# A change to a kernel

A Trainium2 kernel in Tile. Each change is traced through the code before it is run; then its result is given, and at the end why.

## The inputs

From the reference program:

~~~python
D_MODEL = 1024
BATCH = 1
SEQ = 256
DEPTH = 2
HEAD_DIM = 64
ROPE_THETA = 500000.0
ROT_DIM = HEAD_DIM // 4
BLOCK = 128
EPS = 1e-6
NEG = -1e30
DILATED_PATTERNS = ((128, 1), (512, 4), (2048, 16))
A_HEADS_PER_GROUP = 4
A_HEADS = A_HEADS_PER_GROUP * len(DILATED_PATTERNS)
A_WIDTH = A_HEADS * HEAD_DIM
A_OUT = A_HEADS_PER_GROUP * HEAD_DIM
B_HEADS = 4
B_QK_WIDTH = B_HEADS * 2 * HEAD_DIM
B_V_DIM = 2 * HEAD_DIM
B_V_WIDTH = B_HEADS * B_V_DIM
POOL_WINDOWS = (2, 4, 8, 16)
C_GROUPS = len(POOL_WINDOWS)
C_GROUP_DIM = 128
C_WIDTH = C_GROUPS * C_GROUP_DIM
N_BRANCH = 3
OFF_QA = 0
OFF_KA = OFF_QA + A_WIDTH
OFF_VA = OFF_KA + A_WIDTH
OFF_QB = OFF_VA + A_WIDTH
OFF_KB = OFF_QB + B_QK_WIDTH
OFF_VB = OFF_KB + B_QK_WIDTH
OFF_C = OFF_VB + B_V_WIDTH
OFF_G = OFF_C + C_WIDTH
IN_COLS = OFF_G + N_BRANCH * D_MODEL
D_FF = 3584
N_EXPERTS = 8
TOP_K = 2
N_DENSE = (DEPTH + 1) // 2
N_MOE = DEPTH // 2
kernel_name = "hybrid_dilated_diff_pool_moe_block"
~~~

The reference program's inputs, by name, type and shape:

~~~text
x: float32 [1, 256, 1024]
positions: int32 [1, 256]
norm1_g: float32 [2, 1024]
w_in: float32 [2, 1024, 7424]
b_gate: float32 [2, 3, 1024]
diff_lambda: float32 [2, 4, 64]
diff_subln_g: float32 [2, 128]
pool_w: float32 [2, 4, 128, 128]
pool_scale: float32 [2, 512]
w_proj_a: float32 [2, 256, 1024]
w_proj_b: float32 [2, 512, 1024]
w_proj_c: float32 [2, 512, 1024]
w_out: float32 [2, 1024, 1024]
norm2_g: float32 [2, 1024]
ffn_w_gate: float32 [1, 1024, 3584]
ffn_w_up: float32 [1, 1024, 3584]
ffn_w_down: float32 [1, 3584, 1024]
moe_router: float32 [1, 1024, 8]
moe_w_gate: float32 [1, 8, 1024, 3584]
moe_w_up: float32 [1, 8, 1024, 3584]
moe_w_down: float32 [1, 8, 3584, 1024]
final_norm_g: float32 [1024]
~~~

## The kernel

This version passes the check below. Parts that the changes do not touch are left out, as marked.

~~~python
# ... lines 1 to 5 stand in the diff
from concourse import mybir
from concourse._compat import with_exitstack
F32 = mybir.dt.float32
F32R = mybir.dt.float32r
BF16 = mybir.dt.bfloat16
I32 = mybir.dt.int32
AF = mybir.ActivationFunctionType
OP = mybir.AluOpType
AX = mybir.AxisListType
T, DM, DEPTH, HD = 256, 1024, 2, 64
NT, KD = T // 128, DM // 128
EPS, NEG = 1e-6, -1e30
AH = 12
OFF_QA, OFF_KA, OFF_VA, OFF_QB, OFF_KB, OFF_VB, OFF_C, OFF_G = 0, 768, 1536, 2304, 2816, 3328, 3840, 4352
# ... lines 20 to 26 stand in the diff
PI = math.pi
def _constants():
    parts, off = [], {}
    def put(name, a):
        off[name] = (sum(p.shape[1] for p in parts), a.shape[1])
        parts.append(np.ascontiguousarray(a, dtype=np.float32))
    i = np.arange(128)
    put("ident", np.eye(128))
    q = np.arange(T)[:, None]
    k = np.arange(T)[None, :]
    for g, (w, d) in enumerate(DIL):
        ok = (q >= k) & ((q - k) % d == 0) & ((q - k) // d <= w // d)
        m = np.where(ok, 0.0, NEG)
        put(f"mask{g}", np.concatenate([m[:128, :128], m[128:]], axis=1))
    m = np.where(q >= k, 0.0, NEG)
    put("mask3", np.concatenate([m[:128, :128], m[128:]], axis=1))
    s = np.arange(T)[:, None]
    t = np.arange(T)[None, :]
    for g, w in enumerate(POOL_WINDOWS):
        cnt = np.minimum(t + 1, w).astype(np.float32)
        b = np.where((s <= t) & (s > t - w), np.float32(1) / cnt, np.float32(0)) - (s == t)
# ... lines 48 to 57 stand in the diff
def _two_pi_parts(n, bits):
    parts, rest = [], 2 * PI
    for _ in range(n):
        e = math.floor(math.log2(rest)) - bits + 1
        c = math.floor(rest / 2.0 ** e) * 2.0 ** e
        parts.append(c)
        rest -= c
    return parts + [rest]
class Cols:
    def __init__(self, pieces, per):
        self.pieces, self.per = pieces, per
    def at(self, k, i, n=128):
        return [a[:, k % self.per, i * n:(i + 1) * n] for a in self.pieces[k // self.per]]
    def dest(self, k, n, i):
        return [a[:, k % self.per:k % self.per + n, i * 128:(i + 1) * 128] for a in self.pieces[k // self.per]]
@with_exitstack
def trunk(ctx: ExitStack, tc: tile.TileContext, coff, cst, x, positions, norm1_g, w_in, b_gate, diff_lambda,
          diff_subln_g, pool_w, pool_scale, w_proj_a, w_proj_b, w_proj_c, w_out, norm2_g,
# ... lines 76 to 81 stand in the diff
    CAPS = {"tmp": 4, "P": 6, "PT": 3, "A": 2, "B": 2}
    AHEAD, AHEAD2 = 4, 3
    NRAW, NRAW2, NRAW3, NPAIR = 3, 5, 3, 3
    cp = ctx.enter_context(tc.tile_pool(name="const", bufs=1))
    wp = ctx.enter_context(tc.tile_pool(name="weights", bufs=1))
    sp = ctx.enter_context(tc.tile_pool(name="state", bufs=1))
    pp_cm = [tc.tile_pool(name="psum", bufs=4, space=bass.MemoryType.PSUM)]
# ... lines 89 to 91 left out
        return pp[0].tile([128, 512], F32, tag="acc", name="acc")
    def tmp():
        return pp[0].tile([128, 512], F32, tag="tmp", name="tmp")
    def gu():
        return pp[0].tile([128, 1024], F32, tag="gu", name="gu", bufs=2)
    plan, halves = [], []
    def by_tiles(src):
# ... lines 99 to 107 stand in the diff
        first.append(len(halves) - n // step)
    def use(src, fn):
        use_views([by_tiles(src)], fn)
    def use_group(srcs, fn):
        ids = []
        for s in srcs:
            use(s, None)
            ids += plan.pop()[1]
# ... lines 116 to 122 stand in the diff
    def pump(limit=1 << 30):
        while st["dma"] < min(len(raws), limit):
            u = st["dma"]
            ring = next((q for q in rings if q[3] < q[2]), None)
            if ring is None:
                return
            ring[3] += 1
            r = ring[0].tile([128, 2048], F32, tag=ring[1], name=ring[1], bufs=ring[2])
            o = 0
            for v in raws[u]:
                nk, c = v.shape[1], v.shape[2]
                rk = r[:, o:o + nk * c].rearrange("p (k c) -> p k c", k=nk)
                for a, b in ((0, 2), (2, 4)) if limit == 1 else ((0, nk),):
                    nc.sync.dma_start(rk[:, a:b], v[:, a:b])
# ... lines 137 to 149 stand in the diff
        while st["conv"] < min(upto, len(halves)):
            j = st["conv"]
            u, o, n = halves[j]
            c = raws[u][0].shape[2]
            convert_hi(j + 1)
            hi = conv_t[j]
# ... lines 156 to 170 stand in the diff
    def add_bg(name, gen, prio=5):
        it = [name, gen, prio, 0, None, {}, {}]
        bg.append(it)
        bg.sort(key=lambda t: t[2])
        advance(it)
    def advance(it):
# ... lines 177 to 180 left out
        except StopIteration:
            bg.remove(it)
    def allowed(it, rush=False):
        if it[4] is not None and not it[4]() or not rush and it[3] > st["half"]:
            return False
        return all(n + sum(o[5].get(k, 0) for o in bg if o is not it) <= CAPS[k] for k, n in it[6].items())
# ... lines 187 to 195 left out
    def finish_bg(name=""):
        while pending(name):
            it = next((it for it in bg if it[0].startswith(name) and allowed(it, True)), None)
            if it is None:
# ... lines 200 to 202 left out
    def ahead(j):
        return AHEAD if halves[j][2] == 1024 else AHEAD2
    def run_plan():
        for op in plan:
            if op[0] == "f":
                op[1](*op[2])
                continue
            js = [j for u in op[1] for j in range(first[u], first[u + 1] if u + 1 < len(first) else len(halves))]
            if op[0] == "w":
# ... lines 212 to 217 stand in the diff
                    convert(js[n] + 1)
                    return conv_t[js[n]]
                op[2](get, js[0])
# ... lines 221 to 227 stand in the diff
        PE.matmul(ps, xh, wl, start=start, stop=False)
        PE.matmul(ps, xh, wh, start=False, stop=False)
        PE.matmul(ps, xl, wh, start=False, stop=stop)
    def split(hi, lo, src, scale=None):
        split_hi(hi, src, scale)
        split_lo(hi, lo, src, scale)
    def split_hi(hi, src, scale):
        S.activation(hi, src, AF.Copy, scale=1.0 if scale is None else scale)
    def split_lo(hi, lo, src, scale):
        if scale is None:
            V.tensor_tensor(lo, src, hi.bitcast(F32), op=OP.subtract)
        else:
            V.scalar_tensor_tensor(lo, src, scale, hi.bitcast(F32), op0=OP.mult, op1=OP.subtract)
    def const(name, lo=0, hi=None):
        o, n = coff[name]
        return cst[:, o + lo:o + (n if hi is None else hi)]
    def load_const(name, pool=None):
        t = (pool or cp).tile([128, coff[name][1]], F32, tag=name, name=name)
        nc.sync.dma_start(t, const(name))
        return t
    xt = [sp.tile([128, DM], F32, tag=f"x{i}", name=f"x{i}") for i in range(NT)]
    def bcast(src, n, tag, bufs=1, pool=None):
        t = (pool or sp).tile([128, n], F32, tag=tag, name=tag, bufs=bufs)
        nc.sync.dma_start(t, bass.AP(tensor=src.tensor, offset=src.offset, ap=[[0, 128], [1, n]]))
        return t
    def gain(src):
        return bcast(src, DM, "gain")
    junk = cp.tile([128, 256], BF16, tag="junk", name="junk")
    V.memset(junk, 0.0)
    def warm(n):
        p = tmp()
        for _ in range(2 * n):
            PE.matmul(p[:, :256], junk[:, :128], junk, start=True, stop=True)
    def small(n, name, dt=F32, bufs=2):
        return sp.tile([128, n], dt, tag=name, name=name, bufs=bufs)
    def rsqrt(ssq, n, mean, mul=1.0, step=lambda: None):
        v = small(n, f"rv{n}")
        V.tensor_scalar(v, ssq[:, 0:n], -0.5 / mean, -0.5 * EPS, op0=OP.mult, op1=OP.add)
        step()
        r = small(n, f"rr{n}")
        V.tensor_scalar(r.bitcast(I32), v.bitcast(I32), -0.5, float(0x5f3759df - 2 ** 30 - 2 ** 22), op0=OP.mult, op1=OP.add)
        step()
        a = small(n, f"ra{n}")
        for it in range(3):
# ... lines 272 to 275 left out
            V.scalar_tensor_tensor(r, a, 1.5, r, op0=OP.add, op1=OP.mult)
# ... lines 277 to 280 left out
    def columns(src, name):
        t = small(KD, name, bufs=1)
        nc.sync.dma_start(t, src.rearrange("(k p) -> p k", p=128))
        return [t[:, k:k + 1] for k in range(KD)]
    def gained(i, n):
        if n == 0:
            st["y", i] = sp.tile([128, DM], F32, tag="nat", name="nat", bufs=2)
        c = slice(n * 512, (n + 1) * 512)
        V.tensor_tensor(st["y", i][:, c], xt[i][:, c], st["gb"][:, c], op=OP.mult)
    def add(i, n, ps):
        c = slice(n * 512, (n + 1) * 512)
        V.tensor_tensor(xt[i][:, c], xt[i][:, c], ps[n][i], op=OP.add)
    def squares(i, n):
# ... lines 294 to 296 left out
        S.activation(st["sq"], xt[i][:, n * 512:(n + 1) * 512], AF.Square,
                     accum_out=st["ssq"][:, n * 2 + i:n * 2 + i + 1])
    def inv_rms(step=lambda: None):
        q = st["ssq"]
        V.tensor_tensor(q[:, 0:2], q[:, 0:2], q[:, 2:4], op=OP.add)
# ... lines 302 to 305 left out
    def transposed(y, i, dst, k0, scale=None, bank=tmp):
        p = bank()
        for k in range(4):
            PE.transpose(p[:, k * 128:(k + 1) * 128], y[:, k * 128:(k + 1) * 128], ident)
        n = 1 if isinstance(scale, list) else min(4, dst.per)
        parts = []
        for k in range(0, 4, n):
            hi, lo = dst.dest(k0 + k, n, i)
            parts.append((hi, lo, p[:, k * 128:(k + n) * 128].rearrange("p (k t) -> p k t", k=n),
                          scale[k0 + k] if n == 1 else scale))
        for hi, lo, src, sc in parts:
            split_hi(hi, src, sc)
        for hi, lo, src, sc in parts:
            split_lo(hi, lo, src, sc)
    def new_hT():
        return Cols([[sp.tile([128, KD, T], F32R, tag=t, name=t) for t in ("hTh", "hTl")]], KD)
    def pieces(pool, tag, bufs, n):
        return Cols([[pool.tile([128, 2, T], F32R, tag=tag, name="cols", bufs=bufs) for _ in range(2)]
                     for _ in range(n // 2)], 2)
# ... lines 325 to 329 left out
    def last_group(ps, mm, route=False):
        def fn(get, j):
            hs = [get(n) for n in range(4)]
            convert(j + 5)
            for n in range(2):
                mm(0, n, hs)
            for n in range(2):
                add(0, n, ps)
                gained(0, n)
            convert(j + 6)
            mm(1, 0, hs)
            add(1, 0, ps)
            gained(1, 0)
            begin_T(0, raw=route)
            if route:
                for n in range(2):
                    squares(0, n)
                squares(1, 0)
                convert_hi(j + 7)
            else:
                convert(j + 7)
            mm(1, 1, hs)
            add(1, 1, ps)
            if route:
                rings.append([sp, "hTl", 1, 0])
                pump()
                convert(st["hi"])
                squares(1, 1)
                begin_T(1, halves=(0,), raw=True)
            else:
                gained(1, 1)
                convert(j + 8)
# ... lines 362 to 365 left out
    def first_group(ps, bank, start=False, func=None):
        def mm(i, hs, k, last=False):
            group_mm(ps[i], st["hT"], hs, k * 2, i, k == 0, last)
        def fn(get, j):
            if start:
                hs = [get(n) for n in range(2)]
                mm(0, hs, 0)
                begin_T(1, bank, raw=True, scale=g_cols)
                mm(1, hs, 0)
                hs = [get(n) for n in range(2, 4)]
                mm(0, hs, 2, True)
                convert(j + 5)
                for i in range(NT):
                    for n in range(2):
                        squares(i, n)
                mm(1, hs, 2, True)
            else:
                hs = [get(n) for n in range(3)]
                mm(0, hs, 0)
                hs += [get(3)]
                begin_T(1, bank)
                mm(0, hs[3:], 3, True)
                convert(j + 6)
                for i in range(NT):
                    for n in range(2):
                        squares(i, n)
                mm(1, hs, 0, True)
            if func is not None:
                table(func)
            if start:
                tables = rope_tables()
                inv_rms(lambda: next(tables))
                add_bg("tables", rest(tables), 0)
            else:
                inv_rms()
            convert(j + 9)
        return fn
    def group_mm(ps, hT, hs, k0, i, start, stop):
        k = k0
        nk = sum(h[0].shape[1] for h in hs)
        for hi, lo in hs:
# ... lines 407 to 461 left out
    def mixer(l):
        L = {}
        lam_init = 0.8 - 0.6 * math.exp(-0.3 * l)
        def mt(shape, tag, bufs=1, dt=F32):
# ... lines 466 to 493 left out
        def z_block(c, n, evac):
            state = {}
            def half(h, hi, lo):
# ... lines 497 to 499 left out
                nk = hi.shape[1]
                k0 = state.get("k", 0)
# ... lines 502 to 504 left out
            def fn(h, hi, lo):
                if "n" not in state:
                    half(0, hi, lo)
                else:
                    half(1, hi, lo)
                state["n"] = 1
                if state["k"] == KD:
                    evac([p[:, :n] for p in state["ps"]])
# ... lines 513 to 551 left out
        def ev_nat(key, w, c0=0):
# ... lines 553 to 584 left out
        def attn_a(h):
# ... lines 586 to 631 left out
            for i in range(NT):
                dst = L["oa"][:, i, h * 64:(h + 1) * 64]
                for g in range(3):
                    src = o[:, i * 192 + g * 64:i * 192 + (g + 1) * 64]
# ... lines 636 to 754 left out
        def proj(n, g, w, key, alloc, mid=None):
            state = {"k": 0}
            nk = w.shape[1] // 128
            def fn(h, hi, lo):
                if h == 0:
                    state["ps"] = [alloc(), alloc()]
                for i in range(NT):
                    for kk in range(hi.shape[1]):
                        k = state["k"] + kk
                        xh, xl = L[key].at(k, i)
                        mm3(state["ps"][i], xh, xl, hi[:, kk], lo[:, kk], k == 0, k == nk - 1)
                state["k"] += hi.shape[1]
                if state["k"] < nk:
                    if mid is not None:
                        mid[0](*mid[1:])
                    return
                for i in range(NT):
                    t = L["gate", n, g, i]
                    if g == 2:
                        if n == 0:
                            L["mix", i] = sp.tile([128, DM], F32, tag="nat", name="nat", bufs=2)
                        V.scalar_tensor_tensor(L["mix", i][:, n * 512:(n + 1) * 512], t, 1.0, state["ps"][i],
                                               op0=OP.add, op1=OP.mult)
                    else:
                        V.scalar_tensor_tensor(t, t, 1.0, state["ps"][i], op0=OP.add, op1=OP.mult)
                        mx = L["mix", i][:, n * 512:(n + 1) * 512]
                        V.tensor_tensor(mx, mx, t, op=OP.add)
# ... lines 782 to 836 left out
        def out_fn(kk, n):
            def fn(h, hi, lo):
                if kk == 0 and h == 0:
                    W[n] = [acc(), acc()]
                for i in range(NT):
                    group_mm(W[n][i], L["mT"], [(hi, lo)], kk * 4 + h * 2, i, kk == 0 and h == 0, False)
# ... lines 843 to 853 left out
    def ffn(wg, wu, wd):
        F = {}
        def gate_up(key, w, b, mid=None):
            state = {"k": 0}
            def fn(h, hi, lo):
                if state["k"] == 0:
                    bank = acc if key == "g" and b == 1 else tmp
                    F[key] = [bank(), bank()]
                k0 = state["k"]
                for i in range(NT):
                    group_mm(F[key][i], st["hT"], [(hi, lo)], k0, i, k0 == 0, k0 + 2 == KD)
                state["k"] += 2
            for kk in range(2):
                use(w[kk * 512:(kk + 1) * 512, b * 512:(b + 1) * 512], fn)
                if kk == 0 and mid is not None:
                    do(*mid)
        def act(b):
            F["a"] = []
            for i in range(NT):
                s = mp.tile([128, 512], F32, tag="gate", name="gate", bufs=12)
                S.activation(s, F["g"][i], AF.Silu, scale=of(st["r"], i))
                a = mp.tile([128, 512], F32, tag="gate", name="gate", bufs=12)
                V.scalar_tensor_tensor(a, F["u"][i], of(st["r"], i), s, op0=OP.mult, op1=OP.mult)
                F["a"].append(a)
        def aT(b):
            F["aT", b] = pieces(mp, "gate", 12, 4)
            for i in range(NT):
                transposed(F["a"][i], i, F["aT", b], 0)
        def down(b, mid=None):
            for n in range(2):
                if n and mid is not None:
                    do(*mid)
                def fn(h, hi, lo, n=n):
                    if b == 0 and h == 0:
                        F["y", n] = [acc(), acc()]
                    for i in range(NT):
                        group_mm(F["y", n][i], F["aT", b], [(hi, lo)], h * 2, i, b == 0 and h == 0, False)
                use(wd[b * 512:(b + 1) * 512, n * 512:(n + 1) * 512], fn)
        gs = [None, None]
        def start():
            F["g"] = [tmp(), tmp()]
            gs[:] = F["g"]
        do(start)
        use_group([wg[kk * 512:(kk + 1) * 512, 0:512] for kk in range(2)], first_group(gs, acc, func=AF.Silu))
        for b in range(NBF):
            if b == 1:
                do(lambda: st.update(gb=gain(norm1_g[1])))
            if b:
                gate_up("g", wg, b, (aT, b - 1))
            gate_up("u", wu, b)
            do(act, b)
            if b:
                down(b - 1, (aT, b) if b == NBF - 1 else None)
        b = NBF - 1
        Y = [None, None]
        do(lambda: Y.__setitem__(slice(0, 2), [F["y", 0], F["y", 1]]))
        do(lambda: st.update(new=new_hT))
        def mm(i, n, hs):
            group_mm(Y[n][i], F["aT", b], hs[2 * n:2 * n + 2], 0, i, False, True)
        use_group([wd[b * 512:(b + 1) * 512, n * 512:(n + 1) * 512] for n in range(2)], last_group(Y, mm))
    def router_loads():
        R["wr"] = small(KD * NE, "wr", bufs=1)
        nc.sync.dma_start(R["wr"].rearrange("p (k e) -> p k e", e=NE), moe_router[0].rearrange("(k p) e -> p k e", p=128))
        R["g"] = columns(norm2_g[1], "gT")
        for n in ("tri", "low", "iota"):
            R[n] = load_const(n)
    def router_consts():
        R["r"] = cp.tile([128, KD, 2, NE], F32R, tag="rr", name="rr")
        w = R["wr"].rearrange("p (k e) -> p k e", e=NE)
        for k in range(KD):
            V.tensor_scalar(w[:, k], w[:, k], R["g"][k], None, op0=OP.mult)
        split(R["r"][:, :, 0], R["r"][:, :, 1], w)
# ... lines 926 to 930 left out
    def open_ring():
        mpa_cm.__exit__(None, None, None)
        E["cm1"] = tc.tile_pool(name="ring", bufs=1, side="right")
        rings.append([E["cm1"].__enter__(), "raw2", NRAW2, 0])
        pump()
    def open_moe():
        mp_cm.__exit__(None, None, None)
        E["cm"] = tc.tile_pool(name="moe", bufs=1)
# ... lines 939 to 946 stand in the diff
    def route(j0):
        low, trib, oneb = R["low"], R["tri"], R["one"]
        selb = ep.tile([128, NT, NE], BF16, tag="selb", name="selb")
        gate = ep.tile([128, NT, NE], F32, tag="gates", name="gates")
        posm = ep.tile([128, NT, NE], F32, tag="posm", name="posm")
        sel, lg, rank = (ep.tile([128, NT, NE], F32, tag=n, name=n) for n in ("sel", "lg", "rank"))
        lgp = tmp()
        def logits(i):
            for k in range(KD):
                for j, x in enumerate(st["hT"].at(k, i)):
                    PE.matmul(lgp[:, i * 16:i * 16 + 16], x, R["r"][:, k].rearrange("p a e -> p (a e)"),
                              start=k == 0 and j == 0, stop=k == KD - 1 and j == 1)
        def top2():
# ... lines 960 to 962 left out
            V.tensor_tensor(lg, lg, p[:, :, 1], op=OP.add)
            yield
            rows = lg[:, :, None, :].to_broadcast([128, NT, NE, NE])
            cols = lg[:, :, :, None].to_broadcast([128, NT, NE, NE])
            gt = ep.tile([128, NT, NE, NE], F32, tag="P0", name="gt")
            ge = ep.tile([128, NT, NE, NE], F32, tag="P1", name="ge")
            V.tensor_tensor(ge, rows, cols, op=OP.is_equal)
            V.tensor_tensor(gt, rows, cols, op=OP.is_gt)
            for i in range(NT):
                V.tensor_tensor(ge[:, i], ge[:, i], low.rearrange("p (a b) -> p a b", a=NE), op=OP.mult)
            yield
            V.tensor_tensor(gt, gt, ge, op=OP.add)
            yield
            V.tensor_reduce(rank, gt, axis=AX.X, op=OP.add)
# ... lines 977 to 981 left out
        begin_T(1, halves=(1,), raw=True)
# ... lines 983 to 985 left out
        E["ring"][3] -= 2
        pump()
# ... lines 988 to 993 left out
        PE.matmul(pos_p[:, 0:NE], trib, selb[:, 0], start=True, stop=True)
        PE.matmul(pos_p[:, NE:2 * NE], oneb, selb[:, 0], start=True, stop=False)
        PE.matmul(pos_p[:, NE:2 * NE], trib, selb[:, 1], start=False, stop=True)
        PE.matmul(cnt_p[:, 0:NE], oneb, selb[:, 0], start=True, stop=False)
        PE.matmul(cnt_p[:, 0:NE], oneb, selb[:, 1], start=False, stop=True)
        warm(WARM[2])
        convert_hi(j0 + NPAIR - 1)
        V.scalar_tensor_tensor(posm.rearrange("p i e -> p (i e)"), pos_p[:, :NT * NE], 1.0,
                               sel.rearrange("p i e -> p (i e)"), op0=OP.add, op1=OP.mult)
        R["h"] = [st["y", i] for i in range(NT)]
        R["gate"], R["posm"], R["lg"], R["sel"], R["r"] = gate, posm, lg, sel, st["r"]
        R["nS"] = ep.tile([128, NE], F32, tag="nS", name="nS")
        R["cnts"] = ep.tile([128, NE], F32, tag="cnts", name="cnts")
        V.tensor_scalar(R["nS"], cnt_p[:, 0:NE], 64.5, -1.0, op0=OP.is_lt, op1=OP.mult)
        V.tensor_copy(R["cnts"], cnt_p[:, 0:NE])
    def scale_h():
        for i in range(NT):
            for n in range(2):
                y = R["h"][i][:, n * 512:(n + 1) * 512]
                S.activation(y, y, AF.Copy, scale=of(R["r"], i))
                yield
        st["gb"] = gain(final_norm_g)
    def count():
        mx = small(1, "cmax", bufs=1)
        V.tensor_reduce(mx, R["cnts"], axis=AX.X, op=OP.max)
        R["cnt"] = small(1, "cnti", I32, bufs=1)
        V.tensor_copy(R["cnt"], mx)
# ... lines 1021 to 1031 stand in the diff
        V.tensor_reduce(m, lg, axis=AX.X, op=OP.max)
        V.scalar_tensor_tensor(m, m, -1.0, r[:, 0:NT], op0=OP.mult, op1=OP.mult)
        yield
        ex = small(NT * NE, "gex").rearrange("p (i e) -> p i e", i=NT)
        for i in range(NT):
            S.activation(ex[:, i], lg[:, i], AF.Exp, bias=of(m, i), scale=of(r, i))
        table(AF.Silu)
        yield
        V.tensor_tensor(ex, ex, sel, op=OP.mult)
        d = small(NT, "gd")
        V.tensor_reduce(d, ex, axis=AX.X, op=OP.add)
        V.reciprocal(d, d)
        V.tensor_tensor(gate, ex, d[:, :, None].to_broadcast([128, NT, NE]), op=OP.mult)
    def open_psum():
        pp_cm[0].__exit__(None, None, None)
        pp_cm[0] = tc.tile_pool(name="psum2", bufs=2, space=bass.MemoryType.PSUM, reuse_waits="tile")
# ... lines 1048 to 1059 stand in the diff
            for i in range(NT):
                args = (None, OP.is_equal) if r is None else (of(r, i), OP.is_equal, OP.mult)
                V.tensor_scalar(X["P"][i], R["iota"][:, base:base + 128], R["posm"][:, i, e:e + 1], *args)
# ... lines 1063 to 1080 stand in the diff
                    kk = q * 4 + k
# ... lines 1082 to 1089 stand in the diff
            p = tmp()
            for i in range(NT):
                PE.transpose(p[:, i * 128:(i + 1) * 128], X["P"][i], ident)
            for i in range(NT):
                PE.matmul(p[:, T:T + 1], X["P"][i], R["gate"][:, i, e:e + 1], start=i == 0, stop=i == NT - 1)
            X["PT"] = ep.tile([128, T], F32R, tag="PT", name="PT")
# ... lines 1096 to 1140 stand in the diff
            X, n = R[e], BLOCKS[b][1]
            X["s"] = ep.tile([128, 1024], F32, tag="s", name="s", bufs=1)
            S.activation(X["s"][:, :n], X["g"][:, :n], AF.Silu)
        def times_up(e, b):
            X, n = R[e], BLOCKS[b][1]
# ... lines 1146 to 1180 stand in the diff
            X = R[e]
            if n == 0:
                X["ys"] = sp.tile([128, 2, 2, 512], F32R, tag="hTl", name="ys")
            split(X["ys"][:, 0, n], X["ys"][:, 1, n], X["y"][:, n * 512:n * 512 + 512], X["sg"])
# ... lines 1185 to 1192 stand in the diff
        def combine(e):
            for n in range(2):
                scale(e, n)
                yield
            for n in range(2):
                for i in range(NT):
                    yield
                    add_rows(n, i, scatter(e, n, i))
        def last(e):
            ps = [scatter(e, 0, i) for i in range(NT)]
            scale(e, 1)
            for i in range(NT):
# ... lines 1205 to 1210 stand in the diff
            do(open_psum)
# ... lines 1212 to 1232 stand in the diff
                do(lambda e=e: add_bg("slots", slots2(e)))
            more = e + 1 < NE
# ... lines 1235 to 1241 stand in the diff
                if b == 0:
                    do(lambda e=e: add_bg(f"S{e}", combine(e - 1)))
# ... lines 1244 to 1255 stand in the diff
    mp_cm = tc.tile_pool(name="mix", bufs=1)
    mp = mp_cm.__enter__()
    mpa_cm = tc.tile_pool(name="attn", bufs=1, side="right")
    mpa = mpa_cm.__enter__()
    masks = []
    for g in range(4):
        masks.append(mpa.tile([128, 384], F32, tag=f"mask{g}", name=f"mask{g}"))
    R, E = {}, {}
    class Late:
        def __getattr__(self, n):
            return getattr(E["p"], n)
    ep = Late()
    def begin():
        table(AF.Copy)
        warm(WARM[0])
        st.update(new=new_hT)
        begin_T(0, raw=True, scale=g_cols)
# ... lines 1273 to 1278 left out
    do(route, len(halves))
    moe(0, moe_w_gate[0], moe_w_up[0], moe_w_down[0])
    rings.append([wp, "raw", NRAW, 0])
    nc.sync.dma_start(xt[0], x[0, 0:128])
    ident = load_const("ident")
    g_cols = columns(norm1_g[0], "gT")
    pump(1)
    nc.sync.dma_start(xt[1], x[0, 128:256])
    inv = load_const("inv")
# ... lines 1288 to 1290 left out
    pump()
    run_plan()
    most = nc.values_load(R["cnt"][0:1, 0:1], min_val=0, max_val=T)
    with tc.If(most > 128):
        moe(128, moe_w_gate[0], moe_w_up[0], moe_w_down[0])
        pump()
        run_plan()
    ssq = small(2 * NT, "fssq", bufs=1)
    junk2 = tmp()
    ys = [sp.tile([128, DM], F32, tag="nat", name="nat", bufs=2) for _ in range(NT)]
    for n in range(2):
        c = slice(n * 512, (n + 1) * 512)
        G.tensor_tensor(ys[1][:, c], xt[1][:, c], st["gb"][:, c], op=OP.mult)
    for n in range(2):
        c = slice(n * 512, (n + 1) * 512)
        S.activation(ys[0][:, c], xt[0][:, c], AF.Square, accum_out=ssq[:, n * 2:n * 2 + 1])
        V.tensor_tensor_reduce(junk2, xt[1][:, c], xt[1][:, c], 1.0, 0.0, op0=OP.mult, op1=OP.add,
                               accum_out=ssq[:, n * 2 + 1:n * 2 + 2])
    V.tensor_tensor(ssq[:, 0:2], ssq[:, 0:2], ssq[:, 2:4], op=OP.add)
    r = rsqrt(ssq, NT, DM)
    for n in range(2):
        c = slice(n * 512, (n + 1) * 512)
        V.scalar_tensor_tensor(ys[0][:, c], xt[0][:, c], r[:, 0:1], st["gb"][:, c], op0=OP.mult, op1=OP.mult)
        S.activation(ys[1][:, c], ys[1][:, c], AF.Copy, scale=r[:, 1:2])
        for i in range(NT):
            nc.sync.dma_start(out[0, i * 128:(i + 1) * 128, c], ys[i][:, c])
    pp_cm[0].__exit__(None, None, None)
    E["cm1"].__exit__(None, None, None)
    E["cm"].__exit__(None, None, None)
# ... lines 1320 to 1322 left out
def kernel(**inputs):
    import concourse.bacc as bacc
    from concourse.bass_utils import run_bass_kernel_spmd
# ... lines 1326 to 1328 left out
    for name in _INS:
        a = np.ascontiguousarray(inputs[name])
        arrays[f"in_{name}"] = a
        args.append(nc.dram_tensor(f"in_{name}", a.shape, mybir.dt.from_np(a.dtype), kind="ExternalInput").ap())
    arrays["in_const"] = cst
    c = nc.dram_tensor("in_const", cst.shape, mybir.dt.from_np(cst.dtype), kind="ExternalInput").ap()
    args.append(nc.dram_tensor("out_x", (1, T, DM), F32, kind="ExternalOutput").ap())
# ... lines 1336 to 1339 left out
~~~

## The check

Each version is built for the chip and then run in the instruction-level simulator with its race detector on. The run must end, and the outputs must be finite and agree with the reference within bounds. A version can fail by a data race, a semaphore race, a deadlock, NaN or inf, wrong values, a read of memory that it has not written, or a refusal by the build. The simulator fills memory that was never written with NaN and refuses most reads of bytes that still belong to an earlier tile. Tile gives a tile its slot at its first write; tiles of one tag take their slots in the order in which the code first writes them, while other ready work may be reordered; a deadlock over slots is found when the kernel is built.

## Change 1, to the kernel above

~~~diff
--- before.py
+++ after.py
@@ -1,5 +1,5 @@
 import math
-from contextlib import ExitStack
+from contextlib import ExitStack, nullcontext
 import numpy as np
 import concourse.bass as bass
 import concourse.tile as tile
@@ -20,7 +20,6 @@
 DFF, NE = 3584, 8
 NBF = DFF // 512
 BLOCKS = ((0, 1024), (1024, 1024), (2048, 1024), (3072, 512))
-SWITCH = False
 POOL_WINDOWS = (2, 4, 8, 16)
 DIL = ((128, 1), (512, 4), (2048, 16))
 SCALE = HD ** -0.5
@@ -48,10 +47,7 @@
         put(f"band{g}", np.concatenate([b[:128], b[128:, 128:]], axis=1))
     put("iota", np.tile(np.arange(1, 257), (128, 1)))
     put("tri", i[:, None] < i[None, :])
-    apart, pairs = np.concatenate([i[::2], i[1::2]]), i // 2
-    put("apart", np.tile(apart + 1, (128, 1)))
-    put("dif", np.tile(apart - pairs, (128, 1)))
-    put("fold", (i[:, None] - 1 == i[None, :]) & (i[None, :] % 2 == 0))
+    put("upper", np.tile(i // 64 * 64, (128, 1)))
     put("low", np.tile((np.arange(NE)[None, :] < np.arange(NE)[:, None]).reshape(1, -1), (128, 1)))
     put("inv", np.tile(500000.0 ** (-np.arange(0, 16, 2) / 16.0), (128, 1)))
     return np.concatenate(parts, axis=1), off
@@ -76,6 +72,7 @@
           ffn_w_gate, ffn_w_up, ffn_w_down, moe_router, moe_w_gate, moe_w_up, moe_w_down,
           final_norm_g, out):
     nc = tc.nc
+    ACT, DVE, TEN = mybir.EngineType.Activation, mybir.EngineType.DVE, mybir.EngineType.PE
     V, S, G, PE = nc.vector, nc.scalar, nc.gpsimd, nc.tensor
     WARM = (4, 7, 3, 8)
     RA, RB, WA, WB, LROPE, LC, TAB, LBT = 3, 3, 1, 2, 2, 2, 2, 1
@@ -99,9 +96,10 @@
         return src.rearrange("(k p) c -> p k c", p=128)
     def by_rows(src):
         return src.rearrange("(p k) c -> p k c", p=128)
-    def use_views(views, fn, wide=False):
+    def use_views(views, fn, wide=False, expert=None):
         plan.append(("w", [len(raws)], fn))
         raws.append(views)
+        experts.append(expert)
         n = sum(v.shape[1] * v.shape[2] for v in views)
         step = n if wide else 1024
         halves.extend((len(raws) - 1, o, step) for o in range(0, n, step))
@@ -116,7 +114,7 @@
         plan.append(("g", ids, fn))
     def do(fn, *a):
         plan.append(("f", fn, a))
-    raws, first = [], []
+    raws, first, experts = [], [], []
     raw_t, conv_t = {}, {}
     st = {"dma": 0, "conv": 0, "hi": 0, "rate": 2, "half": 0}
     rings = []
@@ -137,13 +135,24 @@
                 o += nk * c
             raw_t[u] = (r, ring)
             st["dma"] += 1
+    def let_go(u):
+        ring = raw_t.pop(u)[1]
+        if ring[1] == "hTl":
+            rings.remove(ring)
+        ring[3] -= 1
+        pump()
+    def unless_few(engine, e):
+        if e is None or "few" not in R:
+            return nullcontext()
+        return tc.If(R["few"][engine][e] == 0)
     def convert_hi(upto):
         while st["hi"] < min(upto, len(halves)):
             u, o, n = halves[st["hi"]]
             if o == 0:
                 st["wh"] = wp.tile([128, 2048], F32R, tag="wh", name="wh", bufs=NPAIR)
             hi = st["wh"][:, o:o + n]
-            S.activation(hi, raw_t[u][0][:, o:o + n], AF.Copy)
+            with unless_few(ACT, experts[u]):
+                S.activation(hi, raw_t[u][0][:, o:o + n], AF.Copy)
             conv_t[st["hi"]] = hi
             st["hi"] += 1
     def convert(upto):
@@ -156,15 +165,13 @@
             if o == 0:
                 st["wl"] = wp.tile([128, 2048], F32R, tag="wl", name="wl", bufs=NPAIR)
             lo = st["wl"][:, o:o + n]
-            V.tensor_tensor(lo, raw_t[u][0][:, o:o + n], hi.bitcast(F32), op=OP.subtract)
-            conv_t[j] = [t.rearrange("p (k c) -> p k c", c=c) for t in (hi, lo)]
+            raw = raw_t[u][0][:, o:o + n]
+            with unless_few(DVE, experts[u]):
+                V.tensor_tensor(lo, raw, hi.bitcast(F32), op=OP.subtract)
+            conv_t[j] = [t.rearrange("p (k c) -> p k c", c=c) for t in (hi, lo, raw)[:2 if experts[u] is None else 3]]
             st["conv"] += 1
-            if j + 1 == len(halves) or halves[j + 1][0] != u:
-                ring = raw_t.pop(u)[1]
-                if ring[1] == "hTl":
-                    rings.remove(ring)
-                ring[3] -= 1
-                pump()
+            if experts[u] is None and (j + 1 == len(halves) or halves[j + 1][0] != u):
+                let_go(u)
     bg = []
     def ready(lag=1, when=None, **holds):
         return lag, when, holds
@@ -212,6 +219,8 @@
                 for h, j in enumerate(js):
                     convert(j + ahead(j))
                     op[2](h, *conv_t.pop(j))
+                    if experts[halves[j][0]] is not None:
+                        let_go(halves[j][0])
                     step_bg()
             else:
                 def get(n):
@@ -221,7 +230,7 @@
                 for j in js:
                     conv_t.pop(j)
                 step_bg()
-        for q in (plan, halves, raws, first):
+        for q in (plan, halves, raws, first, experts):
             q.clear()
         st.update(dma=0, conv=0, hi=0)
     def mm3(ps, xh, xl, wh, wl, start, stop):
@@ -939,8 +948,7 @@
         E["p"] = E["cm"].__enter__()
         hT = Cols([[E["p"].tile([128, KD, T], F32R, tag="raw3", name="h2T", bufs=NRAW3) for _ in range(2)]], KD)
         st["new"] = lambda: hT
-        for n in ("apart", "dif", "fold"):
-            R[n] = load_const(n, E["p"])
+        R["upper"] = load_const("upper", E["p"])
         E["ring"] = [E["p"], "raw3", NRAW3, 2]
         rings.append(E["ring"])
         pump()
@@ -1021,11 +1029,8 @@
     def flags():
         si = small(NE, "si", I32, bufs=1)
         V.tensor_scalar(si, R["nS"], -1.0, None, op0=OP.mult)
-        R["few"] = nc.values_load_multi_w_load_instructions(si[0:1, :], engines=(mybir.EngineType.PE,),
-                                                            min_val=0, max_val=1)[1]
-        fold = ep.tile([128, 128], F32R, tag="foldr", name="foldr")
-        S.activation(fold, R["fold"], AF.Copy)
-        R["F"] = fold
+        R["few"] = {n: nc.values_load_multi_w_load_instructions(si[0:1, :], engines=(n,), min_val=0, max_val=1)[1]
+                    for n in (ACT, DVE, TEN)}
     def gates():
         lg, sel, gate, r = R["lg"], R["sel"], R["gate"], R["r"]
         m = small(NT, "gm")
@@ -1048,12 +1053,14 @@
         pp[0] = pp_cm[0].__enter__()
         CAPS["tmp"] = 2
     def moe(base, wg, wu, wd):
-        def arms(e):
-            if base or not SWITCH:
+        def few(e):
+            if base:
                 yield False
-            else:
-                for i in tc.Switch({mybir.EngineType.PE: R["few"][e]}, 2):
-                    yield i == 1
+                return
+            with tc.If(R["few"][TEN][e] == 0) as c:
+                yield False
+            with c.Else():
+                yield True
         def one_hot(e, r=None):
             X = R.setdefault(e, {})
             X["P"] = [ep.tile([128, 128], F32, tag=f"P{i}", name=f"P{i}") for i in range(NT)]
@@ -1063,18 +1070,17 @@
         def one_hot2(e):
             X = R[e]
             X["P"] = [ep.tile([128, 128], F32, tag=f"P{i}", name=f"P{i}") for i in range(NT)]
-            io = ep.tile([128, 128], F32, tag="rows", name="rows")
-            if base:
-                V.tensor_scalar(io, R["apart"], float(base), None, op0=OP.add)
-            elif SWITCH:
-                V.scalar_tensor_tensor(io, R["dif"], R["nS"][:, e:e + 1], R["apart"], op0=OP.mult, op1=OP.add)
-            else:
-                io = R["apart"]
+            io = R["iota"][:, base:base + 128]
+            if not base:
+                io = ep.tile([128, 128], F32, tag="rows", name="rows")
+                V.scalar_tensor_tensor(io, R["upper"], R["nS"][:, e:e + 1], R["iota"][:, 0:128], op0=OP.mult, op1=OP.add)
             for i in range(NT):
                 V.tensor_scalar(X["P"][i], io, R["posm"][:, i, e:e + 1], None, OP.is_equal)
         def gather(e):
             X = R[e]
-            xg = X["xg"] = sp.tile([128, KD, 256], F32R, tag="hTh", name="xg")
+            xg = sp.tile([128, 2, KD, 128], F32R, tag="hTh", name="xg")
+            x = ep.tile([128, KD, 128], F32, tag="xf", name="xf", bufs=1)
+            X["xg"] = [xg[:, 0], xg[:, 1], x]
             for q in range(2):
                 p = tmp()
                 for k in range(4):
@@ -1082,8 +1088,12 @@
                     for i in range(NT):
                         PE.matmul(p[:, k * 128:(k + 1) * 128], R["h"][i][:, kk * 128:(kk + 1) * 128], X["P"][i],
                                   start=i == 0, stop=i == NT - 1)
-                d = xg[:, q * 4:q * 4 + 4].rearrange("p k (s j) -> p k s j", j=2)
-                split(d[:, :, :, 0], d[:, :, :, 1], p.rearrange("p (k s) -> p k s", k=4))
+                c = slice(q * 4, q * 4 + 4)
+                parts(*(t[:, c] for t in X["xg"]), p.rearrange("p (k s) -> p k s", k=4))
+        def parts(hi, lo, x, src):
+            split(hi, lo, src)
+            if not base:
+                S.activation(x, src, AF.Copy)
         def slots2(e):
             yield ready(1, lambda: not pending("gates"), tmp=1)
             X = R[e]
@@ -1096,45 +1106,37 @@
             S.activation(X["PT"], p[:, :T], AF.Copy)
             X["sg"] = small(1, "slotg")
             V.tensor_copy(X["sg"], p[:, T:T + 1])
-        def products(e, ps, xt2, k0, hi, lo, cols, start, stop):
-            nk = hi.shape[1]
-            for few in arms(e):
-                if few and R.get("unfolded"):
-                    fps, ft, fn = R["unfolded"]
-                    for c in range(0, fn, 512):
-                        PE.matmul(fps[:, c:c + 512], R["F"], ft[:, c:c + 512], start=False, stop=True,
-                                  skip_group_check=True)
+        def products(e, ps, x, k0, hi, lo, raw, cols, start, stop, at=None):
+            nk, n = hi.shape[1], cols.stop - cols.start
+            for f in few(e):
                 for kk in range(nk):
-                    a = k0 + kk
-                    for o in range(0, cols.stop - cols.start, 512):
-                        w = slice(o, o + 512)
-                        out = ps[:, cols.start + o:cols.start + o + 512]
-                        fst, lst = start and kk == 0, stop and kk == nk - 1
-                        if few:
-                            x = xt2[:, a, 0:128]
-                            PE.matmul(out, x, lo[:, kk, w], start=fst, stop=False)
-                            PE.matmul(out, x, hi[:, kk, w], start=False, stop=lst)
-                        else:
-                            mm3(out, xt2[:, a, 0:256:2], xt2[:, a, 1:256:2], hi[:, kk, w], lo[:, kk, w], fst, lst)
-            R["unfolded"] = None
-        def fold_copy(e, key, n):
-            if base or not SWITCH:
-                return
-            ft = ep.tile([128, 1024], F32R, tag="ft", name="ft", bufs=1)
-            S.activation(ft[:, :n], R[e][key][:, :n], AF.Copy)
-            st["ft"] = (R[e][key], ft, n)
-        def fold_next():
-            R["unfolded"] = st.get("ft")
+                    k = k0 + kk
+                    fst, lst = start and kk == 0, stop and kk == nk - 1
+                    if not f:
+                        for o in range(0, n, 512):
+                            w = slice(o, o + 512)
+                            mm3(ps[:, cols.start + o:cols.start + o + 512], x[0][:, k], x[1][:, k], hi[:, kk, w], lo[:, kk, w],
+                                fst, lst)
+                        continue
+                    q, c = at(k) if at else (k, 0)
+                    w = x[2][:, q, c:c + 64]
+                    if n == 512 and cols.start + n < ps.shape[1] or cols.start:
+                        r = cols.start // 512 * 64
+                        PE.matmul(ps[r:r + 64, 0:512], w, raw[:, kk], start=fst, stop=lst)
+                    else:
+                        for j in range(2):
+                            PE.matmul(ps[j * 64:j * 64 + 64, 0:n // 2], w, raw[:, kk, j * n // 2:(j + 1) * n // 2], start=fst,
+                                      stop=lst)
         def gate_up(e, key, w, b, after):
             c0, n = BLOCKS[b]
             rows = 2048 * 128 // n
             nu = DM // rows
             for u in range(nu):
-                def fn(h, hi, lo, u=u):
+                def fn(h, hi, lo, raw=None, u=u):
                     if u == 0:
                         R[e][key] = gu()
-                    products(e, R[e][key], R[e]["xg"], u * rows // 128, hi, lo, slice(0, n), u == 0, u == nu - 1)
-                use_views([by_tiles(w[u * rows:(u + 1) * rows, c0:c0 + n])], fn, True)
+                    products(e, R[e][key][:, 0:n], R[e]["xg"], u * rows // 128, hi, lo, raw, slice(0, n), u == 0, u == nu - 1)
+                use_views([by_tiles(w[u * rows:(u + 1) * rows, c0:c0 + n])], fn, True, None if base else e)
                 for f in after.get(u, ()):
                     do(*f)
         def silu(e, b):
@@ -1146,35 +1148,46 @@
             V.tensor_tensor(X["s"][:, :n], X["s"][:, :n], X["u"][:, :n], op=OP.mult)
         def aT(e, b):
             X, n = R[e], BLOCKS[b][1]
-            X["aT", b] = t = ep.tile([128, 8, 256], F32R, tag="aT", name="aT", bufs=2)
-            even_first = t.rearrange("p k (r c j) -> p k c r j", r=2, j=2)
+            if (e, b) == seq[-1]:
+                t = sp.tile([128, 2, 8, 128], F32R, tag="hTh", name="aT")
+                x = ep.tile([128, KD, 128], F32, tag="xf", name="af", bufs=1)
+            else:
+                t = ep.tile([128, 2, 8, 128], F32R, tag="aT", name="aT", bufs=1)
+                x = ep.tile([128, 4, 128], F32, tag="af", name="af", bufs=1)
+            X["aT", b] = [t[:, 0], t[:, 1], x]
             rows = X["s"].rearrange("p (u q k) -> p u k q", k=2, q=128)
             for q in range(0, n // 128, 4):
                 p = tmp()
                 for k in range(4):
                     PE.transpose(p[:, k * 128:(k + 1) * 128], rows[:, (q + k) // 2, (q + k) % 2], ident)
-                d = [even_first[:, q:q + 4, :, :, j] for j in range(2)]
-                split(*d, p.rearrange("p (k c r) -> p k c r", k=4, r=2))
+                src = p.rearrange("p (k s) -> p k s", k=4)
+                split(t[:, 0, q:q + 4], t[:, 1, q:q + 4], src)
+                if not q and not base:
+                    m = n // 256
+                    S.activation(x[:, 0:m], src[:, 0:m], AF.Copy)
         def down(e, b, after):
             c0, n = BLOCKS[b]
             last = (e, b) == (NE - 1, len(BLOCKS) - 1)
             nu = n // 256
             for u in range(nu):
-                def fn(h, hi, lo, u=u):
+                def fn(h, hi, lo, raw=None, u=u):
                     X = R[e]
                     if b == 0 and u == 0:
                         X["y"] = pp[0].tile([128, 1024], F32, tag="y", name="y", bufs=1)
                     end = b == len(BLOCKS) - 1
+                    m = n // 256
+                    def at(k):
+                        return k % m, k // m * 64
                     if last:
-                        products(e, X["y"], X["aT", b], 0, hi, lo, slice(u * 512, u * 512 + 512), False, True)
+                        products(e, X["y"], X["aT", b], 0, hi, lo, raw, slice(u * 512, u * 512 + 512), False, True, at)
                     else:
-                        products(e, X["y"], X["aT", b], u * 2, hi, lo, slice(0, 1024), b == 0 and u == 0,
-                                 end and u == nu - 1)
+                        products(e, X["y"], X["aT", b], u * 2, hi, lo, raw, slice(0, 1024), b == 0 and u == 0,
+                                 end and u == nu - 1, at)
                 if last:
                     use_views([by_rows(wd[e, c0 + q * 256:c0 + q * 256 + 256, u * 512:u * 512 + 512]) for q in range(2)],
-                              fn, True)
+                              fn, True, None if base else e)
                 else:
-                    use_views([by_rows(wd[e, c0 + u * 256:c0 + u * 256 + 256, :])], fn, True)
+                    use_views([by_rows(wd[e, c0 + u * 256:c0 + u * 256 + 256, :])], fn, True, None if base else e)
                 for f in after.get(u, ()):
                     do(*f)
         def scale(e, n):
@@ -1185,8 +1198,11 @@
         def scatter(e, n, i):
             X = R[e]
             p = tmp()
-            for j in range(2):
-                PE.matmul(p, X["PT"][:, i * 128:(i + 1) * 128], X["ys"][:, j, n], start=j == 0, stop=j == 1)
+            t = slice(i * 128, (i + 1) * 128)
+            for f in few(e):
+                for j in range(2):
+                    r, m = (slice(n * 64, n * 64 + 64), 0) if f else (slice(0, 128), n)
+                    PE.matmul(p, X["PT"][r, t], X["ys"][r, j, m], start=j == 0, stop=j == 1)
             return p
         def add_rows(n, i, p):
             V.tensor_tensor(xt[i][:, n * 512:(n + 1) * 512], xt[i][:, n * 512:(n + 1) * 512], p, op=OP.add)
@@ -1205,6 +1221,8 @@
                 add_rows(0, i, ps[i])
             for i in range(NT):
                 add_rows(1, i, scatter(e, 1, i))
+        nb = len(BLOCKS)
+        seq = [(e, b) for e in range(NE) for b in range(nb)]
         here = len(halves)
         do(lambda: one_hot(0, R["r"] if base == 0 else None))
         if base == 0:
@@ -1212,21 +1230,16 @@
             do(lambda: convert(here + NPAIR - 1))
         do(gather, 0)
         if base == 0:
-            if SWITCH:
-                do(flags)
+            do(flags)
             do(lambda: convert(here + NPAIR))
             do(lambda: add_bg("gates", gates()))
             do(lambda: add_bg("h2", scale_h(), 4))
             do(count)
-        nb = len(BLOCKS)
-        seq = [(e, b) for e in range(NE) for b in range(nb)]
         for j, (e, b) in enumerate(seq):
             n = BLOCKS[b][1]
             nu = n // 256
             gate_up(e, "g", wg[e], b, {1: [(aT, *seq[j - 1])]} if j else {})
-            do(fold_copy, e, "g", n)
-            gate_up(e, "u", wu[e], b, {0: [(fold_next,)], 1: [(silu, e, b)]})
-            do(fold_copy, e, "u", n)
+            gate_up(e, "u", wu[e], b, {0: [(silu, e, b)]})
             if b == 1:
                 do(one_hot2, e)
             if b == 2:
@@ -1235,7 +1248,7 @@
             if b == nb - 1 and more:
                 do(one_hot, e + 1)
             if j:
-                after = {0: [(fold_next,)], 1: [(times_up, e, b)]}
+                after = {0: [(times_up, e, b)], 1: []}
                 if b == nb - 1:
                     after[1].append((gather, e + 1) if more else (aT, e, b))
                 down(*seq[j - 1], after)
@@ -1244,12 +1257,7 @@
                 if b == 1:
                     do(finish_bg)
             else:
-                def fold_alone(e=e, b=b):
-                    if not base and SWITCH:
-                        fold_next()
-                        products(e, None, None, 0, np.zeros((1, 0)), None, slice(0, 0), False, False)
-                    times_up(e, b)
-                do(fold_alone)
+                do(times_up, e, b)
         e = NE - 1
         down(*seq[-1], {0: [(scale, e, 0)]})
         do(last, e)
~~~

### Trace

1. Hunks in order.
- `nullcontext` is imported; `SWITCH` goes.
- Constants `apart`, `dif`, `fold` give way to `upper` (0 for i<64, 64 above).
- `ACT, DVE, TEN` are named; `experts` gains one entry per raw unit.
- `let_go` holds the ring release. `convert_hi` and `convert` sit in `tc.If(few == 0)` on ACT and DVE. `conv_t` gains `raw`. Expert units are released after use.
- `open_moe` loads `upper`; `flags` loads counts on three engines; `few(e)` is an If/Else on PE.
- `one_hot2`, `gather`: new `xg` layout and F32 `xf`.
- `products`: the few arm multiplies F32 by raw weights into 64-partition halves.
- `aT`: `aT` with bufs=1, `af`, and `hTh`/`xf` for the last block.
- `down` gets `at`; `scatter` gets two arms.
- The loop drops the folds and moves `silu` to u=0; `flags` always runs.

2. Names. `R["few"]` is written in `flags`, after `gather(0)` and before the first `products`. Units converted earlier meet `"few" not in R` and convert unconditionally; their raw tile is still held, so either arm has its operand. `raw` is bound in `convert` before `conv_t.pop(j)`. The route group uses only its own units, whose `experts` entry is None, so its entries keep two elements.

3. Can skipped conversions be read? ACT skips `hi` and DVE skips `lo` on the same flag value. The only readers are `V.tensor_tensor(lo, raw, hi...)`, under the DVE flag, and `mm3`, in the PE arm where `few == 0`. All three flags come from the same `si`. No unwritten weight reaches an instruction here.

4. Rings. A raw slot now lives until use. Rings are raw 3, raw2 5 and raw3 3, of which h2T first holds 2, plus one `hTl`. Wide units run 3 ahead, below 8, and are used in DMA order, so a free slot appears with each use. Does the unit parked in `hTl` collide with `ys`, which has the same tag? At most ten or so units are in flight around routing, while `ys` of expert 0 is written in `scale`, after all its downs, about 40 units later. `let_go` removes that ring first. This closes.

5. Space. The per-partition `aT` cost was 2 x 8192 = 16384 B. Now `aT` 8192 + `af` 2048 + `xf` 4096 = 14336 B. Three 512 B constants become one. The footprint shrinks.

6. `aT` with bufs=1. `aT(seq[j-1])` runs inside `gate_up(e,"g",b)` of trip j, after `down(seq[j-2])` of trip j-1. For the last pair (7,3) it runs after u=1 of `down(7,2)`, which still reads the old tile at u=2,3. `if (e, b) == seq[-1]` moves it to `hTh`/`xf`, whose last readers were expert 7's gate/up products. It closes.

7. Is the few path ever taken? The flag is count < 64.5. 256 tokens times top 2 give 512 assignments over 8 experts, average 64. The smallest count is at most 64, so at least one expert takes the few arm for any input.

8. Few arm, gate, b=0: `ps` is [128,1024], cols 0:1024, n=1024. `n == 512 and ...` is false and `cols.start` is 0, so the else branch runs. j=0 writes `ps[0:64, 0:512]` from raw columns 0:512; j=1 writes `ps[64:128, 0:512]` from raw columns 512:1024. The stationary is F32 [128,64], moving F32 [128,512], one bank, column start 0 or 64. These are legal. The two halves start in different quadrants, so each `start` clears only its own bits. Columns 512:1024, the tile's second bank, get no write in this arm. For b=3 (n=512) the arm writes columns 0:256 only, while `ps` covers 0:512.

9. Who reads those columns? `silu` is unchanged: `S.activation(X["s"][:, :n], X["g"][:, :n], AF.Silu)` with n=1024, outside any If. It reads columns 512:1024 of a `gu` tile whose only run-time writes are to 0:512. Could another write cover them? The fold that used to touch them is gone, and `products` is the only printed writer of `R[e][key]`. The `f == False` arm writes them in the program but does not execute for this expert. `times_up` does the same with `X["u"][:, :n]`.

10. What is in those bytes? The `psum` pool (4 acc + 4 tmp) covered all 8 banks; `psum2` lays gu 2x2, y 2 and tmp 2 over them. The second bank of a gu tile therefore holds an old acc/tmp tile, or the previous gu tile if an earlier expert was not few. These bytes still belong to an earlier tile. Zeroing is not present anywhere; `gu()` only calls `tile`.

11. Does the arithmetic use them? `aT` transposes q=0..3 from `s` columns 0:512 and copies `x[:, 0:m]` with m=4. `at(k)` gives (k%4, k//4*64), matching hidden columns 0:512 in rows 0:64 and the rest in rows 64:128. With n=512, m=2 works likewise, reading columns 0:256. The q=4 pass carries only junk into `t`, which the few arm does not read. So results would be right if stale bytes were tolerated; the fault is the read itself.

12. `y` has the same shape. The few arm fills `y[0:64, 0:512]` and `y[64:128, 0:512]`; the last down sends cols.start 512 to r=64, consistent. `scale(e, 1)` splits `X["y"][:, 512:1024]`, unwritten by this tile at run time. `scatter` then reads only `ys[r, j, 0]` with r = n*64, correct because `upper` with `nS` = -1 duplicates slots 0..63 in 64..127.

13. `scatter` arms: both write the full `p` [128,512], the few arm with K=64 at partition 0 or 64. Both operands are F32R and the result is complete, so no gap appears in `add_rows`.

14. Base pass: `experts` None gives two-element `conv_t`, `fn`'s `raw=None` covers it, and `io = iota[:, 128:256]` exists within 256 columns. `x` is never written and never read. It closes.

15. Weighing. No ordering, space or operand fault was found. Index algebra for the few arm is consistent, so wrong values are unlikely. The certain event is step 9: the first few expert's `silu` reads half of a PSUM tile that its executed arm did not write, with old tile contents beneath. The simulator is expected to refuse that read. The remaining doubt is whether its ownership record follows executed writes or the program's static ones; under the latter the version would pass.

Verdict before the run: it reads memory that it has not written, or goes out of bounds (chance of passing: 32 in 100).

### Result

The version read memory that it had not written, or went out of bounds.

~~~text
RuntimeError: Attempt to read data for psum tensor gu_6771 (id: 298) accessed memory that's potentially conflicting with
  - tmp_6419 (line 91, id: 291)
  - tmp_6490 (line 91, id: 294)
~~~

## Trying a fix

Step 9 found the fault: the few arm leaves columns 512:1024 of `gu_6771` unwritten when `silu` reads them; `tmp_6419` and `tmp_6490` are the earlier owners. Step 12's `y` and step 8's b=3 tiles share it. Separately, expert 7's `scale(e, 0)` precedes u=1, which fills `ps[64:128]`.

~~~diff
--- before.py
+++ after.py
@@ -1110,4 +1110,7 @@
             nk, n = hi.shape[1], cols.stop - cols.start
             for f in few(e):
+                if f and start:
+                    for o in range(n // 2, n, 256):
+                        PE.matmul(ps[:, o:o + 256], junk[:, :128], junk, start=True, stop=True)
                 for kk in range(nk):
                     k = k0 + kk
@@ -1260,5 +1263,5 @@
                 do(times_up, e, b)
         e = NE - 1
-        down(*seq[-1], {0: [(scale, e, 0)]})
+        down(*seq[-1], {1: [(scale, e, 0)]})
         do(last, e)
     mp_cm = tc.tile_pool(name="mix", bufs=1)
~~~

Zero products of `junk` now own the upper half of every `g`, `u` and `y` tile before its few-arm group opens, so whole-width reads find zeros. For n=512 the fill shares a bank with the group; its start comes first and clears bits only, so the sums survive. Moving `scale(e, 0)` behind u=1 completes rows 64 to 127 for `scatter`. No space is added. The first failure may still hide value or race faults in the few arm. Chance of passing: 77 in 100.

The patched version passed the check.

The run confirms that the patch cures the fault for the check; it was not run on a chip. "upper half of every `g`, `u` and `y` tile" is too wide: the fill is few-arm only, and columns 256:512 for b=3. Moving `scale(e, 0)` matters only if expert 7 is few; no run tested it alone. Narrowing the reads per arm is another place.

## Why change 1 failed

The rule comes from the message and the check's statement: executed writes decide who owns the bytes, so the `mm3` writes of an arm that is not executed count for nothing. Before the change, every executed arm wrote the full width through `mm3`, which protected `silu`, `times_up` and `scale`. The added zeros feed no used result. By the code the stale half is discarded as well: `aT` copies `x[:, 0:m]`, and the few `scatter` reads only `ys[r, j, 0]` (not run).

On a chip. Only the checker objects to this; by the code and the pages no harm to the result on a chip follows (not run).

The trace in hindsight. Steps 8 to 10 decided it.

Two phrases are false. Step 1 says that `flags` loads counts; `si` holds a 0 or 1 per expert, made from `nS`, and not the token counts. Step 9 says "The fold that used to touch them is gone". With `SWITCH = False`, the old `arms` yielded only False and `fold_copy` returned at once, so no fold ran; `mm3` wrote those columns.

The doubt in step 15 is settled: the record follows executed writes, not the program's static ones.

Step 12's second instance, `scale(e, 1)` on `y[:, 512:1024]`, was never reached in the failing run. The patched version fills those columns at b=0, u=0. Steps 11 and 12 rightly find the stale half unused, but step 12's "consistent" leaves out the order for expert 7: `scale(e, 0)` stood before u=1, whose few arm still adds to `y[64:128, 0:512]`. By the code `scale(e, 0)` would read an unfinished sum if expert 7 were few; no run showed it.

To carry over. When a run-time branch gains an arm that writes a tile in a narrower layout, compare the columns that arm writes with every read placed outside the branch, because the other arm's writes do not count for this simulator. Check the first tiles of a reopened PSUM pool in particular.
